# A change to a kernel

A Trainium2 kernel in raw Bass. Each change is traced through the code before it is run; then its result is given, and at the end why.

## The inputs

From the reference program:

~~~python
D_MODEL = 2048
BATCH = 1
SEQ = 256
DEPTH = 2
CHUNK = 64
EPS = 1e-6
D_POOL = D_MODEL // 2
POOL_WINDOWS = (2, 4, 8, 16)
N_POOL_GROUPS = len(POOL_WINDOWS)
POOL_GROUP = D_POOL // N_POOL_GROUPS
D_CONV = D_MODEL // 2
CONV_K = 31
D_AB_IN = D_POOL + 2 * D_CONV
D_SHORT = D_MODEL
SHORT_K = 3
D_FF = 4 * D_MODEL
N_EVEN = (DEPTH + 1) // 2
N_ODD = DEPTH // 2
DEPTH_2 = 1
N_ATT_HEADS = 8
HEAD_DIM = 128
ATT_WIDTH = N_ATT_HEADS * HEAD_DIM
MOBA_BLOCK = 256
MOBA_TOPK = 3
Q_CHUNK = 128
N_SGU_GROUPS = 8
SGU_GROUP_DIM = 128
SGU_WIDTH = N_SGU_GROUPS * SGU_GROUP_DIM
SGU_CHUNK = 128
IN_SPLITS = (ATT_WIDTH, ATT_WIDTH, ATT_WIDTH, ATT_WIDTH,
             SGU_WIDTH, SGU_WIDTH, SGU_WIDTH,
             D_MODEL, D_MODEL)
IN_WIDTH = 4 * ATT_WIDTH + 3 * SGU_WIDTH + 2 * D_MODEL
NEG_INF = -1e30
_drawn_inputs = setup_inputs
def setup_inputs(seed=0):
    out = dict(first_inputs(seed))
    for name, value in second_inputs(seed + 1).items():
        if name != "x":
            out[name + "_2"] = value
    return out
def setup_inputs(seed=0):
    import zlib
    import numpy as np
    out = dict(_drawn_inputs(seed))
    spreads = {}
    factors = {'ffn_pre_g': 2.84,
     'ffn_post_g': 3.299,
     'conv_ln_g': 4.443,
     'conv_ln_b': 5.141,
     'norm_g_2': 8.0,
     'q_norm_g_2': 30.011,
     'k_norm_g_2': 30.722,
     'sgu_norm_g_2': 27.69,
     'b_spatial_2': 5.959}
    for name, (base, spread) in spreads.items():
        noise = np.random.default_rng([zlib.crc32(name.encode()), seed]).standard_normal(out[name].shape)
        drawn = base * np.exp(spread * noise) if base else spread * noise
        out[name] = __import__('jax').numpy.asarray(drawn.astype(out[name].dtype))
    for name, factor in factors.items():
        out[name] = (out[name] * factor).astype(out[name].dtype)
    return out
~~~

## The kernel

This version passes the check below. Parts that the changes do not touch are left out, as marked.

~~~python
import numpy as np
import concourse.bass as bass
from concourse import mybir
from concourse.alu_op_type import AluOpType as ALU
from collections import namedtuple
from contextlib import ExitStack
F32 = mybir.dt.float32
F32R = mybir.dt.float32r
ACT = mybir.ActivationFunctionType
AXIS = mybir.AxisListType
P = 128
TOK = 256
NT = TOK // P
D = 2048
CH = 512
GK = CH // P
NG = D // CH
# ... lines 18 to 31 left out
W_ATT = HEADS * HD
RAW_SLOTS = 3
SPLIT_SLOTS = 6
# ... lines 35 to 38 left out
TURN_STEPS = 8
# ... lines 40 to 60 left out
C_L0, C_M0, C_L1, C_M1, C_L2 = 0, 14, 62, 78, 126
N_CHUNKS = 160
# ... lines 63 to 66 left out
def chunk_table(t):
    table = [None] * N_CHUNKS
    def put(c, w, row0, nk, col0, buf, group0, halves, by_token=False):
# ... lines 70 to 91 left out
        for k, part in enumerate((1, 2, 0)):
# ... lines 93 to 96 left out
    for r, (part, j) in enumerate(((0, 0), (0, 1), (1, 0), (1, 1), (2, 0), (2, 1), (3, 0), (3, 1), (5, 0), (5, 1),
                                   (4, 0), (6, 0), (4, 1), (6, 1))):
        put(C_L2 + r, w, 0, 16, part * W_ATT + j * CH, "A", 0, pre(4))
    for n in range(NG):
        r = C_L2 + 14 + 4 * n
        put(r, w, 0, 16, 7 * W_ATT + n * CH, "A", 0, pre(4))
        put(r + 1, w, 0, 16, 7 * W_ATT + D + n * CH, "A", 0, pre(4))
        put(r + 2, t["w_proj_a_2"][0], 0, 8, n * CH, "B", 0, lambda g: ("ao", g))
        put(r + 3, t["w_proj_b_2"][0], 0, 8, n * CH, "B", 2, lambda g: ("zb", g - 2))
        put(C_L2 + 30 + n, t["w_out_2"][0], 0, 16, n * CH, "A", 0, lambda g: ("merged", g), n == NG - 1)
    return table
ATT_TASKS = []
for _h in range(HEADS + 1):
    ATT_TASKS += [("scores", _h)] * (_h < HEADS) + [("turn", _h - 1)] * (_h > 0)
    ATT_TASKS += [("exp", _h)] * (_h < HEADS) + [("values", _h - 1)] * (_h > 0)
ATT_RATE = 0.76
def att_tasks(r, i):
# ... lines 114 to 120 stand in the diff
DVE_TAPS = []
for _b in (0, 2, 4, 6):
    DVE_TAPS += [(_b, _k) for _k in range(CONV_K)] + [(_b, "join")]
DVE_TAPS += [(7, _k) for _k in range(EARLY_TAPS, CONV_K)] + [(7, "join0"), (7, "join1")]
# ... lines 125 to 141 left out
def turn_order():
    two = range(2)
# ... lines 144 to 162 left out
    for r in range(8, 14):
        for i in range(8):
            if (r, i) in ((11, 1), (13, 1)):
                yield from [("sgu", (r - 11) // 2, tt) for tt in two]
            if (r, i) == (12, 3):
                yield from [("zb", 0, h) for h in two]
            for task, h in att_tasks(r, i):
                if task == "scores":
                    yield ("sc", h)
                elif task == "turn":
                    yield ("pt", h)
                elif task == "values":
                    yield ("av", h)
    yield from [("zb", 1, h) for h in two]
# ... lines 177 to 184 stand in the diff
        if key[0] not in by_vector or key[1] not in by_vector[key[0]]:
            yield key
class Signal:
    def __init__(self, sem, keys):
        self.sem, self.at, self.said = sem, {k: n + 1 for n, k in enumerate(keys)}, 0
    def of(self, *key):
        return self.at[key]
# ... lines 192 to 195 left out
def build(nc, t):
    ctx = ExitStack()
    with ctx:
        def sbuf(name, cols, dt=F32):
            return ctx.enter_context(nc.sbuf_tensor(name, [P, cols], dt))[:, :]
        def semaphore(name):
            return ctx.enter_context(nc.semaphore(name))
        def signal(name, keys):
            return Signal(semaphore(name), list(keys))
# ... lines 205 to 207 left out
        SEQ = []
        for first, end in zip(STAGE[:-1], STAGE[1:]):
            rest = first
            if first > 0:
                for half in range(2):
                    SEQ += [(c, 4 * half + i) for c in (first, first + 1) for i in range(4)]
                rest = first + 2
# ... lines 215 to 222 left out
        STEPS = len(SEQ)
        POS = {step: s for s, step in enumerate(SEQ)}
        S0 = [POS[c, 0] for c in range(N_CHUNKS)] + [STEPS]
        S_END = [POS[c, n_steps[c] - 1] + 1 for c in range(N_CHUNKS)]
# ... lines 227 to 233 left out
        STEPS_PER_LOAD = GK // STEP_K
# ... lines 235 to 251 left out
        halves = {}
# ... lines 253 to 262 left out
        conv_in = conv_in_flat.rearrange("p (b t) -> p b t", b=8)
# ... lines 264 to 278 left out
        vg = conv_in_flat[:, 0:NT * W_ATT].rearrange("p (t c) -> p t c", t=NT)
        h_T = conv_out_flat[:, 0:GK * TOK].rearrange("p (k t) -> p k t", k=GK)
        side_T = [v.rearrange("p (k t) -> p k t", k=GK) for v in (conv_in_flat[:, 0:GK * TOK], conv_in_flat[:, GK * TOK:2 * GK * TOK],
# ... lines 282 to 287 left out
        merged = acc
# ... lines 289 to 300 left out
        hi_made, lo_made, step_done = semaphore("hi_made"), semaphore("lo_made"), semaphore("step_done")
# ... lines 302 to 309 left out
        gain_loaded, ws_loaded, sgu_loaded, out_written = (
            semaphore(n) for n in ("gain_loaded", "ws_loaded", "sgu_loaded", "out_written"))
        tiles = range(NT)
        two = range(2)
# ... lines 314 to 334 left out
        CAST = [k for k in turn_order() if k[0] in ("pre", "mix", "silu", "h", "bg", "ao", "zb", "merged")]
        tile0_done = signal("tile0_done", [(c,) for c in by_token])
        aux_filled = signal("aux_filled", aux)
# ... lines 338 to 340 left out
        hi_cast = signal("hi_cast", CAST)
# ... lines 342 to 355 left out
        dve_took = signal("dve_took", [(c, tt) for c in range(N_CHUNKS) if evicted_by(c) == "DVE" for tt in tiles])
        lo_cast = signal("lo_cast", CAST)
# ... lines 358 to 361 left out
        total_made = signal("total_made", [k for k in ROOTS if k[0] == "ln"] +
                            [("post", p, tt) for p in range(4) for tt in tiles] + [k for k in ROOTS if k[0] in ("qk", "vb")])
# ... lines 364 to 369 left out
        tap_done = signal("tap_done", DVE_TAPS)
        turned = signal("turned", [(l, b, j) for l in two for b in range(NB) for j in two])
        c_turned = signal("c_turned", [(j,) for j in range(NG)])
        b_turned = signal("b_turned", [(j,) for j in range(NG - 1)])
# ... lines 374 to 380 stand in the diff
        aff_made = signal("aff_made", [(j, h) for j in two for h in two])
        silu_made = signal("silu_made", [(j, h) for j in two for h in two])
        short_made = signal("short_made", [(j, k, 2 * h + b) for j in range(NG) for h in two for k in range(SHORT_K) for b in two])
        y_made = signal("y_made", [(j, h) for j in range(NG) for h in two])
        normed = signal("normed", [("qk", r) for r in range(4)] + [("vb", j) for j in two])
# ... lines 386 to 393 left out
        out_made = dve_took
# ... lines 395 to 397 left out
        root_made = signal("root_made", ROOTS)
        tap_added = signal("tap_added", POOL_ADDS)
        gained = signal("gained", [(p, n, tt) for p in range(4) for n in range(NG) for tt in tiles])
# ... lines 401 to 408 stand in the diff
                    p, n = FINISH.index(f), f.index(c)
                    return sum_made.sem, sum_made.of(p, n, tt)
            took = act_took if evicted_by(c) == "ACT" else dve_took
            return took.sem, took.of(c, tt)
        def aux_done(key):
            kind = key[0]
            if kind == "first":
                return par_made.sem, par_made.of("first")
            if kind == "rows":
                return par_made.sem, par_made.of("rows", 3)
            if kind in ("pre", "mix", "zb", "merged"):
                return lo_cast.sem, lo_cast.of(*key)
# ... lines 421 to 423 left out
            if kind in said:
                return said[kind].sem, said[kind].of(*key[1:])
# ... lines 426 to 438 left out
        def z_done(key):
            kind, rest = key[0], key[1:]
            if kind == "rows":
                return aux_filled.sem, aux_filled.of("rows")
            if kind == "v":
                return aux_filled.sem, aux_filled.of("vg", *rest)
            if kind == "c":
                return c_turned.sem, c_turned.of(*rest)
            if kind == "b" and rest[0] < NG - 1:
                return b_turned.sem, b_turned.of(*rest)
            if kind == "ws":
# ... lines 450 to 455 stand in the diff
            if kind in by_pe:
                return aux_filled.sem, aux_filled.of(by_pe[kind], *rest, 1)
            if kind == "n":
                return aux_filled.sem, aux_filled.of("silu", 1, 1)
            if kind == "vb_tmp":
                return total_made.sem, total_made.of("vb", *rest)
            if kind == "gelu":
                return gelu_made.sem, gelu_made.of(*rest)
            if kind == "zb_tmp":
                return zb_gated.sem, zb_gated.of(*rest, 1)
            if kind == "ga":
                return dve_took.sem, dve_took.of(C_L2 + 16 + 4 * rest[0], 1)
            return merged_added.sem, merged_added.of(*rest, 1)
        def z_slot(*key):
            return Z_N[key] % Z_SLOTS
# ... lines 471 to 489 left out
        def wait_chunk(e, c, tt):
            if chunks[c].by_token and tt == 0:
                e.wait_ge(tile0_done.sem, tile0_done.of(c))
            else:
                e.wait_ge(step_done, S_END[c])
# ... lines 495 to 592 left out
                    sem, value = z_free("ws")
# ... lines 594 to 626 left out
        def raw_step(s):
            n, part = divmod(s, STEPS_PER_LOAD)
            return w_raw[:, n % RAW_SLOTS, part * STEP_K * CH:(part + 1) * STEP_K * CH]
        def split_hi_rows(e, s, k):
            part = slice(k * CH, (k + 1) * CH)
            e.wait_ge(rows_loaded[STEP_K * s + k], 16)
            e.activation(w_hi[:, s, part], raw_step(s)[:, part], ACT.Copy).then_inc(half_hi if k == 0 else hi_made, 1)
        def split_hi(e, s):
# ... lines 635 to 638 left out
            n, part = divmod(s, STEPS_PER_LOAD)
# ... lines 640 to 644 left out
        def split_lo_rows(e, s, k):
            slot, part = s % SPLIT_SLOTS, slice(k * CH, (k + 1) * CH)
# ... lines 647 to 660 left out
        def step_matmuls(e, c, i, which, done, between=None):
            ch, s = chunks[c], POS[c, i]
            hi, lo = halves[ch.buf]
            slot, n = s % SPLIT_SLOTS, n_steps[c]
            for k in range(STEP_K):
# ... lines 666 to 673 left out
                for tt in which:
                    tok = slice(tt * P, (tt + 1) * P)
# ... lines 676 to 706 left out
        def pe_program(e):
# ... lines 708 to 713 left out
            def turn(src, *key, parts=two):
                for h in parts:
                    view = aux_begin(*key, h).rearrange("p (k t) -> p k t", k=2)
                    for k in two:
                        for tt in tiles:
                            f = (2 * h + k) * P
                            ins = e.transpose(view[:, k, tt * P:(tt + 1) * P], src(tt, slice(f, f + P)), ident)
                    ins.then_inc(aux_filled(*key, h), 1)
# ... lines 722 to 758 left out
            def turn_z(slot, *key):
                turn(lambda tt, f: z[:, slot, tt, f], *key)
# ... lines 761 to 780 left out
            for c, i in matmul_steps(e, 0):
# ... lines 782 to 789 left out
                if 1 <= c <= 4 and i == 2:
                    q = c - 1
                    e.wait_ge(dve_took.sem, dve_took.of(q, 1))
# ... lines 793 to 796 left out
                    ins.then_inc(aux_filled("vg", q), 1)
# ... lines 798 to 801 left out
                if (c, i) == (8, 2):
                    e.wait_ge(tap_done.sem, tap_done.of(*DVE_TAPS[-1]))
                    e.wait_ge(tap_added.sem, tap_added.of(*POOL_ADDS[-1]))
                    for tt in tiles:
                        for h in two:
# ... lines 807 to 809 left out
                            ins.then_inc(aux_filled("ln", tt, h), 1)
# ... lines 811 to 817 left out
            for c, i in matmul_steps(e, 2):
                j, part = divmod(c - C_L1, 3)
# ... lines 820 to 827 left out
            for c, i in matmul_steps(e, 4):
                r = c - C_L2
                if r == 1 and i in (0, 2):
                    turn_x(4, 2 + i // 2)
                if (r, i) in ((11, 1), (13, 1)):
# ... lines 833 to 835 left out
                    for tt in tiles:
                        b4 = aux_begin("sgu", j, tt)
                        for k in range(HPC):
                            g = HPC * j + k
# ... lines 840 to 855 stand in the diff
            e.wait_ge(act_took.sem, act_took.of(4 + j, 1))
            e.wait_ge(band_made, 8)
            u = z_slot("u", j)
            for h in two:
                g = 2 * j + h
                view = aux_begin("win", j, h).rearrange("p (k t) -> p k t", k=2)
                for k in two:
                    f = slice((2 * h + k) * P, (2 * h + k + 1) * P)
                    e.matmul(view[:, k, :], z[:, u, 0, f], band0[:, g, :], start=True, stop=False)
                    ins = e.matmul(view[:, k, P:], z[:, u, 1, f], band1[:, g, :], start=False, stop=True)
                ins.then_inc(aux_filled("win", j, h), 1)
        def mix_pooled(e, aux_begin, j):
            e.wait_ge(pool_w_loaded, 16)
            pooled = z_flat[z_slot("p", j)].rearrange("p (c t) -> p c t", c=GK)
            for h in two:
# ... lines 871 to 877 left out
                ins.then_inc(aux_filled("mix", j, h), 1)
# ... lines 879 to 883 left out
        def pe_attention(e, aux_begin, task, h):
            if task == "scores":
# ... lines 886 to 888 left out
                e.matmul(ps[:, TOK:3 * P], q_T[:, h, 0:P], k_T[:, h, 0:P], start=True,
                         stop=True).then_inc(aux_filled("sc", h), 1)
            elif task == "turn":
# ... lines 892 to 895 left out
                ins.then_inc(aux_filled("pt", h), 1)
            elif task == "values":
                b4 = aux_begin("av", h)
                e.wait_ge(probs_made.sem, probs_made.of(h))
                e.wait_ge(act_took.sem, act_took.of(C_L2 + 5, 1))
# ... lines 901 to 905 left out
        def act_program(e):
# ... lines 907 to 950 left out
            def hi_plain(buf, group, *key):
                for h in two:
                    view = aux_bank(*key, h).rearrange("p (k t) -> p k t", k=2)
                    kt = GK * group + 2 * h
                    e.wait_ge(aux_filled.sem, aux_filled.of(*key, h))
                    e.activation(halves[buf][0][:, kt:kt + 2, :], view, ACT.Copy).then_inc(hi_cast(*key, h), 1)
# ... lines 957 to 1030 left out
                    e.wait_ge(aux_filled.sem, aux_filled.of("vg", q))
# ... lines 1032 to 1059 left out
            for c, i in split_steps(e, 2, split_hi, at):
                j, part = divmod(c - C_L1, 3)
# ... lines 1062 to 1071 left out
                if (c, i) in GATED_AT:
                    j = GATED_AT.index((c, i)) + 1
                    for h in two:
                        kt = GK * (j - 1) + 2 * h
                        e.wait_ge(y_made.sem, y_made.of(j - 1, h))
                        e.activation(halves["B"][0][:, kt:kt + 2, :], short_out[:, 2 * h:2 * h + 2, :],
                                     ACT.Copy).then_inc(hi_cast("bg", j - 1, h), 1)
# ... lines 1079 to 1081 left out
            for c, i in split_steps(e, 4, split_hi, at):
                r = c - C_L2
                if i == n_steps[c] - 1:
                    if r < 4:
                        to_z(c, ACT.Copy, "qk", r)
                        act_square(e, z[:, z_slot("qk", r), :, :], (act_took.sem, act_took.of(c, 1)), "qk", r)
# ... lines 1088 to 1091 left out
                    elif r < 8:
                        j = r - 6
                        act_sigmoids(e, r, lambda tt: att[:, tt, j * CH:(j + 1) * CH],
                                     (lo_cast.sem, lo_cast.of("pre", 4, NG - 1, 1)))
                    elif r < 10:
                        j = r - 8
                        act_gelu(e, r, vg[:, :, j * CH:(j + 1) * CH], (short_made.sem, short_made.of(NG - 1, SHORT_K - 1, GK - 1)))
# ... lines 1099 to 1105 left out
                    elif r < 30 and (r - 14) % 4 < 2:
                        n, part = divmod(r - 14, 4)
                        to_z(c, ACT.Sigmoid, ("ga", "gb")[part], n)
                early(4, c, i)
                for q in range(4):
                    if since(c, i, C_L2 + q) == sum(QK_TURNS[q]):
                        dst, name = ((q_T, "q_g"), (k_T, "k_g"))[q // 2]
                        for h in two:
# ... lines 1114 to 1116 left out
                            e.activation(out, out, ACT.Copy, scale=par_col(name, 0)).then_inc(qk_made(q, h), 1)
                if r in (9, 10, 11, 13) and i == 0:
                    s = z_slot("gelu", r - 1)
                    e.wait_ge(cubic_made.sem, cubic_made.of(r - 1, 1))
                    e.activation(z[:, s, :, :], z[:, s, :, :], ACT.Sigmoid,
                                 scale=float(GELU_B)).then_inc(sigmoid_made("gelu", r - 1), 1)
# ... lines 1123 to 1131 stand in the diff
                            e.wait_ge(bias_made.sem, bias_made.of(h))
                            ins = e.activation(part, part, ACT.Exp, bias=cols(2, "bias", h)[:, n:n + 1], scale=SCALE,
                                               accum_out=cols(2, "total", h)[:, n:n + 1])
                        ins.then_inc(exp_made(h), 1)
                    elif task == "turn":
                        e.wait_ge(aux_filled.sem, aux_filled.of("pt", h))
                        if h > 0:
                            e.wait_ge(aux_filled.sem, aux_filled.of("av", h - 1))
                        e.activation(probs_T[:, 0:3 * P], aux_bank("pt", h)[:, 0:3 * P], ACT.Copy).then_inc(probs_made(h), 1)
                if (r, i) in AO_AT:
                    j = AO_AT.index((r, i))
                    e.wait_ge(ao_turned.sem, ao_turned.of(j))
                    for h in two:
                        kt = GK * j + 2 * h
                        e.activation(halves["B"][0][:, kt:kt + 2, :], side_T[j][:, 2 * h:2 * h + 2, :],
# ... lines 1147 to 1161 stand in the diff
            s = z_slot("v", q)
            e.wait_ge(root_made.sem, root_made.of("pre", 0))
            free = z_free("v", q)
# ... lines 1165 to 1171 left out
        def act_tap(e, b, k):
            src, w = conv_in[:, b, k:k + TOK], par_col(COL_CONV, 8 * k + b)
            if k == 0:
                e.wait_ge(conv_fed.sem, conv_fed.of("vg", b // 2))
# ... lines 1176 to 1201 left out
        def act_silu(e, j):
# ... lines 1203 to 1206 left out
            for h in two:
                kt = GK * (2 + j) + 2 * h
                e.wait_ge(silu_made.sem, silu_made.of(j, h))
                e.activation(halves["B"][0][:, kt:kt + 2, :], silu_parts(h)[0], ACT.Copy).then_inc(hi_cast("silu", j, h), 1)
# ... lines 1211 to 1241 left out
                    e.wait_ge(total_made.sem, total_made.of("qk", j - 1))
# ... lines 1243 to 1263 left out
        def dve_program(e):
# ... lines 1265 to 1268 left out
            def lo_scaled(buf, kt, gains, *key):
                hi, lo = halves[buf]
# ... lines 1271 to 1282 left out
            def turn_last(p, n):
                if n == 0:
                    e.wait_ge(x_made.sem, x_made.of(p - 1, NG - 1, 1))
                tok = slice(32 * n, 32 * n + 32)
                for q in range(4):
                    feat = slice(32 * q, 32 * q + 32)
# ... lines 1289 to 1292 left out
            def lo_turned(p):
                hi, lo = halves["A"]
# ... lines 1295 to 1300 left out
            def lo_part(p, g, tt, h):
                hi, lo = halves["A"]
                e.wait_ge(hi_cast.sem, hi_cast.of("pre", p, g, tt, h))
                for k in two:
                    kt, tok = GK * g + 2 * h + k, slice(tt * P, (tt + 1) * P)
# ... lines 1306 to 1311 left out
            def lo_begun(h, k):
                hi, lo = halves["A"]
# ... lines 1314 to 1317 left out
            def lo_plain(buf, group, *key):
                hi, lo = halves[buf]
                for h in two:
                    kt = GK * group + 2 * h
                    e.wait_ge(hi_cast.sem, hi_cast.of(*key, h))
                    e.tensor_tensor(lo[:, kt:kt + 2, :], aux_bank(*key, h).rearrange("p (k t) -> p k t", k=2),
                                    hi[:, kt:kt + 2, :].bitcast(F32), ALU.subtract).then_inc(lo_cast(*key, h), 1)
# ... lines 1325 to 1338 left out
            def first_parts(p, tt):
                rest = cols(1, "rest", p, tt)
# ... lines 1341 to 1433 left out
            for c, i in split_steps(e, 2, split_lo, at):
                j, part = divmod(c - C_L1, 3)
# ... lines 1436 to 1470 left out
            for c, i in split_steps(e, 4, split_lo, at):
                r = c - C_L2
                if i == n_steps[c] - 1:
# ... lines 1474 to 1483 left out
                    if r in (8, 9, 10, 12):
# ... lines 1485 to 1487 left out
                        e.tensor_scalar(w, w, GELU_A, 1.0, ALU.mult, ALU.add).then_inc(cubic_made(r, 0), 1)
# ... lines 1489 to 1491 left out
                for q in range(4):
                    if since(c, i, C_L2 + q) == 0:
                        dve_head_sums(e, mean, "qk", q)
                    if since(c, i, C_L2 + q) == 2:
                        dve_head_scale(e, z[:, z_slot("qk", q), :, :], "qk", q)
                if r in (9, 10, 11, 13) and i == 1:
                    out = vg[:, :, (r - 9) * CH:(r - 8) * CH] if r < 11 else z[:, z_slot("ub", (r - 11) // 2), :, :]
                    e.wait_ge(sigmoid_made.sem, sigmoid_made.of("gelu", r - 1))
                    e.tensor_tensor(out, out, z[:, z_slot("gelu", r - 1), :, :], ALU.mult).then_inc(gelu_made(r - 1), 1)
                    if r >= 11:
                        dve_sgu(e, (r - 11) // 2)
                if r in (9, 10) and i == 2:
# ... lines 1504 to 1512 stand in the diff
                if 0 <= n < TURN_STEPS:
                    if n == 0:
                        e.wait_ge(ws_kept.sem, ws_kept.of())
                    raw = z_flat[z_slot("ws")].rearrange("p (g c) -> p g c", g=HEADS)
                    for m in range(2 * n, 2 * n + 2):
                        there, here = (slice(32 * q, 32 * q + 32) for q in divmod(m, 4))
# ... lines 1519 to 1521 left out
                for q in range(4):
                    first_step, steps = QK_TURNS[q]
                    n = since(c, i, C_L2 + q) - first_step
                    if 0 <= n < steps:
                        if n == 0:
                            e.wait_ge(normed.sem, normed.of("qk", q))
                        first = HPC * (q % 2)
                        ins = turn_blocks(e, z[:, z_slot("qk", q), :, :], (q_T, k_T)[q // 2][:, first:first + HPC, :], n, steps)
                        if n == steps - 1:
                            ins.then_inc(qk_turned(q), 1)
                for j, (last, steps) in enumerate((((14, 1), 8), ((15, 7), 10))):
                    n = POS[c, i] - (S0[C_L2 + last[0]] + last[1] + 1 - steps)
                    if 0 <= n < steps:
                        if n == 0:
                            e.wait_ge(o_made.sem, o_made.of(HPC * j + HPC - 1, 1))
                            e.wait_ge(aux_filled.sem, aux_filled.of("sgu", 1, 1))
                        ins = turn_blocks(e, att[:, :, j * CH:(j + 1) * CH], side_T[j], n, steps)
                        if n == steps - 1:
                            ins.then_inc(ao_turned(j), 1)
                if (r, i) in AO_AT:
                    j = AO_AT.index((r, i))
                    for h in two:
                        kt = GK * j + 2 * h
                        e.wait_ge(hi_cast.sem, hi_cast.of("ao", j, h))
                        e.tensor_tensor(halves["B"][1][:, kt:kt + 2, :], side_T[j][:, 2 * h:2 * h + 2, :],
                                        halves["B"][0][:, kt:kt + 2, :].bitcast(F32),
                                        ALU.subtract).then_inc(lo_cast("ao", j, h), 1)
                for g in range(NG - 1):
                    n = POS[c, i] - S0[C_L2 + 18 + 4 * g] - 2
                    if 0 <= n < TURN_STEPS:
                        if n == 0:
                            e.wait_ge(merged_added.sem, merged_added.of(g, 1))
                            e.wait_ge(hi_cast.sem, hi_cast.of("ao", 1, 1))
# ... lines 1555 to 1571 stand in the diff
                part = x[:, 1, D - CH + h * CH // 2:D - CH + (h + 1) * CH // 2]
                ins = e.tensor_tensor(part, main_bank(N_CHUNKS - 1, 1)[:, h * CH // 2:(h + 1) * CH // 2], part, ALU.add)
                ins.then_inc(last_half if h == 0 else dve_took(N_CHUNKS - 1, 1), 1)
        def dve_gate(e, q):
            s = z_slot("v", q)
            for tt in tiles:
                e.wait_ge(gate_made.sem, gate_made.of(q, tt))
                e.scalar_tensor_tensor(z[:, s, tt, 0:QUARTER], main_bank(q, tt)[:, 0:QUARTER], rs(0)[:, tt:tt + 1],
                                       z[:, s, tt, QUARTER:], ALU.mult, ALU.mult).then_inc(dve_took(q, tt), 1)
        def dve_tap(e, b, k):
            out, n = conv_out[:, b, :], tap_done.of(b, k)
            if k == "join":
                e.wait_ge(tap_done.sem, tap_done.of(b, CONV_K - 1))
                e.tensor_tensor(out, tap_sums[1], out, ALU.add).then_inc(tap_done(b, k), 1)
                return
            if b == 7 and k in ("join0", "join1"):
                part = int(k == "join1")
                e.wait_ge(tap_done.sem, n - 1)
                e.wait_ge(tap_added.sem, tap_added.of(7, "join"))
                e.tensor_tensor(out, tap_sums[part], out, ALU.add).then_inc(tap_done(b, k), 1)
# ... lines 1592 to 1594 left out
            if k == first:
                e.wait_ge(conv_fed.sem, conv_fed.of("vg", b // 2))
            if k < first + 2 and b > 0:
                e.wait_ge(tap_done.sem, tap_done.of(b - 2 if b < 7 else 6, "join"))
            if k == 0:
                e.tensor_scalar(sums, src, w, par_col("conv_b", b), ALU.mult, ALU.add).then_inc(tap_done(b, k), 1)
            elif k < first + 2:
                e.tensor_scalar(sums, src, w, None, ALU.mult).then_inc(tap_done(b, k), 1)
            else:
                e.wait_ge(tap_done.sem, tap_done.of(b, k - 2))
                e.scalar_tensor_tensor(out if b < 7 and k == CONV_K - 1 else sums, src, w, sums, ALU.mult,
                                       ALU.add).then_inc(tap_done(b, k), 1)
        def dve_norm(e, mean):
            def stats(tt, h):
                e.wait_ge(aux_filled.sem, aux_filled.of("ln", tt, h))
# ... lines 1610 to 1646 left out
                e.tensor_tensor(halves["B"][1][:, kt:kt + 2, :], silu_parts(h)[0], halves["B"][0][:, kt:kt + 2, :].bitcast(F32),
                                ALU.subtract).then_inc(lo_cast("silu", j, h), 1)
        def turn_blocks(e, src, dst, n, steps=TURN_STEPS):
            for m in range(16 * n // steps, 16 * (n + 1) // steps):
                tok, feat = (slice(32 * q, 32 * q + 32) for q in divmod(m, 4))
                ins = e.transpose(dst[feat, :, :].rearrange("p k (t c) -> p t k c", t=NT)[:, :, :, tok],
                                  src[tok, :, :].rearrange("p t (k c) -> p t k c", k=GK)[:, :, :, feat])
            return ins
# ... lines 1655 to 1663 left out
        def dve_mlp(e, at, finish_last, early, layer):
            p = 1 + 2 * layer
            for c, i in split_steps(e, p, split_lo, at):
# ... lines 1667 to 1679 left out
                for b in range(NB):
                    for j in two:
# ... lines 1682 to 1684 left out
                        if n == TURN_STEPS:
                            for h in two:
                                kt = GK * ((2 * b + j) % NG) + 2 * h
                                e.wait_ge(hi_cast.sem, hi_cast.of("h", layer, b, j, h))
                                e.tensor_tensor(halves["B"][1][:, kt:kt + 2, :], h_T[:, 2 * h:2 * h + 2, :],
                                                halves["B"][0][:, kt:kt + 2, :].bitcast(F32),
                                                ALU.subtract).then_inc(lo_cast("h", layer, b, j, h), 1)
        def short_conv(e, j, h):
            if h == 0:
                e.wait_ge(lo_cast.sem, lo_cast.of("bg", j - 1, 1) if j > 0 else lo_cast.of("h", 0, NB - 1, 1, 1))
                e.wait_ge(set_up.sem, set_up.of("spad"))
                e.wait_ge(c_turned.sem, c_turned.of(j))
            for k in range(SHORT_K):
                for b in (2 * h, 2 * h + 1):
# ... lines 1699 to 1702 left out
                    else:
                        e.wait_ge(short_made.sem, short_made.of(j, k - 1, b))
                        e.scalar_tensor_tensor(out, src, w, out, ALU.mult, ALU.add).then_inc(short_made(j, k, b), 1)
        def gate_short(e, j):
            for h in two:
# ... lines 1708 to 1712 left out
                else:
                    e.wait_ge(aux_filled.sem, aux_filled.of("bg", j, h))
                    gate = aux_bank("bg", j, h).rearrange("p (k t) -> p k t", k=2)
                e.tensor_tensor(y, gate, y, ALU.mult).then_inc(y_made(j, h), 1)
            for h in two:
                kt = GK * j + 2 * h
                e.wait_ge(hi_cast.sem, hi_cast.of("bg", j, h))
                e.tensor_tensor(halves["B"][1][:, kt:kt + 2, :], short_out[:, 2 * h:2 * h + 2, :],
                                halves["B"][0][:, kt:kt + 2, :].bitcast(F32), ALU.subtract).then_inc(lo_cast("bg", j, h), 1)
        def dve_times(e, r, out):
            for tt in tiles:
                e.wait_ge(sigmoid_made.sem, sigmoid_made.of(r, tt))
                e.scalar_tensor_tensor(out(tt), main_bank(C_L2 + r, tt), rs(4)[:, tt:tt + 1], out(tt), ALU.mult,
                                       ALU.mult).then_inc(dve_took(C_L2 + r, tt), 1)
        def dve_proj(e, r):
            n, part = divmod(r - 14, 4)
            c = C_L2 + r
            s = z_slot(("ga", "gb")[part - 2], n)
            for tt in tiles:
                out = merged[:, tt, n * CH:(n + 1) * CH]
                wait_chunk(e, c, tt)
                e.wait_ge(act_took.sem, act_took.of(c - 2, tt))
                if part == 2:
                    e.wait_ge(aux_filled.sem, aux_filled.of("sc", HEADS - 1))
# ... lines 1737 to 1742 stand in the diff
            wait_chunk(e, c, tt)
            e.tensor_tensor(x[:, tt, sl], main_bank(c, tt), x[:, tt, sl], ALU.add).then_inc(dve_took(c, tt), 1)
        def dve_head_sums(e, mean, kind, j):
            sums = cols(NT * HPC, "headsums", kind, j)
            e.wait_ge(square_made.sem, square_made.of(kind, j))
            e.reduce_sum(sums.rearrange("p (t h) -> p t h", t=NT),
                         (qk_squares if kind == "qk" else z[:, z_slot("vb_tmp", j), :, :]).rearrange(
                             "p t (h c) -> p t h c", h=HPC),
                         axis=AXIS.X).then_inc(total_made(kind, j), 1)
            e.wait_ge(total_made.sem, total_made.of(kind, j))
            mean(sums, HD, kind, j)
        def dve_head_scale(e, src, kind, j):
            factors = cols(NT * HPC, "root", kind, j)
            e.wait_ge(root_made.sem, root_made.of(kind, j))
# ... lines 1757 to 1760 left out
            ins.then_inc(normed(kind, j), 1)
        def dve_sgu(e, j):
            u = z_slot("ub", j)
            e.wait_ge(gelu_made.sem, gelu_made.of(10 + 2 * j))
            for tt in tiles:
                b4 = aux_bank("sgu", j, tt)
                e.wait_ge(aux_filled.sem, aux_filled.of("sgu", j, tt))
# ... lines 1768 to 1772 left out
        def dve_attention(e, task, h):
            s = scores[:, h % 2, :]
            parts = (s[:, TOK:3 * P], s[:, 0:TOK])
            if task == "scores":
                top = cols(2, "top", h)
                e.wait_ge(set_up.sem, set_up.of("mask2"))
                e.wait_ge(aux_filled.sem, aux_filled.of("sc", h))
                if h >= 2:
                    e.wait_ge(aux_filled.sem, aux_filled.of("pt", h - 2))
                e.tensor_tensor(s, aux_bank("sc", h)[:, 0:3 * P], mask, ALU.add).then_inc(masked(h), 1)
# ... lines 1783 to 1797 left out
        def pool_program(e):
# ... lines 1799 to 1831 left out
            for g, w in enumerate(WINDOWS):
                for v, width, edge in ((band0[:, g, :], TOK, True), (band1[:, g, :], P, False)):
# ... lines 1834 to 1837 left out
                    if edge:
                        for tok in range(w - 1):
                            e.memset(v[:, tok:tok + 1], 1.0 / (tok + 1)).then_inc(band_steps, 1)
# ... lines 1841 to 1850 left out
                    e.tensor_tensor(v[:, 0:P], v[:, 0:P], ident, ALU.subtract).then_inc(band_made, 1)
# ... lines 1852 to 1860 left out
            e.wait_ge(lo_cast.sem, lo_cast.of("silu", 1, 1))
# ... lines 1862 to 1872 left out
            for j in two:
                root(NT * HPC, "root", "vb", j)
                row = sgu_row.unsqueeze(1).to_broadcast([P, HPC, HD])
                e.wait_ge(normed.sem, normed.of("vb", j))
                for tt in tiles:
                    v3 = vg[:, tt, j * CH:(j + 1) * CH].rearrange("p (h c) -> p h c", h=HPC)
                    e.tensor_tensor(v3, v3, row, ALU.mult).then_inc(vg_made(j, tt), 1)
            for j in two:
                u, s = z_slot("ub", j), z_slot("zb_tmp", j)
                for tt in tiles:
# ... lines 1883 to 1889 stand in the diff
                    e.wait_ge(dve_took.sem, dve_took.of(C_L2 + 17 + 4 * n, tt))
                    e.tensor_tensor(out, out, z[:, s, tt, :], ALU.add).then_inc(merged_added(n, tt), 1)
        band_steps = semaphore("band_steps")
        def pool_add(e, b, m):
# ... lines 1894 to 1896 left out
            if m == "join":
                e.tensor_tensor(out, out, odd_taps, ALU.add).then_inc(tap_added(b, m), 1)
# ... lines 1899 to 1901 left out
            if (b, 2 * m + 1) in ACT_TAPS:
                both = conv_out[:, b:9:8 - b, :]
                e.tensor_tensor(both, both, taps.rearrange("p (k t) -> p k t", k=2), ALU.add).then_inc(tap_added(b, m), 1)
            else:
                e.tensor_tensor(out, out, taps[:, 0:TOK], ALU.add).then_inc(tap_added(b, m), 1)
# ... lines 1907 to 1947 left out
~~~

## The check

Each version is built for the chip and then run in the instruction-level simulator with its race detector on. The run must end, and the outputs must be finite and agree with the reference within bounds. A version can fail by a data race, a semaphore race, a deadlock, NaN or inf, wrong values, a read of memory that it has not written, or a refusal by the build. The simulator fills memory that was never written with NaN and refuses most reads of bytes that still belong to an earlier tile.

## Change 1, to the kernel above

~~~diff
--- before.py
+++ after.py
@@ -114,7 +114,7 @@
     step = 8 * (r - 8) + i
     return ATT_TASKS[int(ATT_RATE * step):int(ATT_RATE * (step + 1))] if 8 <= r < 14 else []
 AO_AT = [(14, 4), (16, 0)]
-MERGED_AT = [(28, 1), (28, 3), (29, 1), (30, 1)]
+MERGED_AT = [(28, 1), (28, 3), (29, 1), (30, 3)]
 QK_TURNS = [(3, 6), (5, 6), (3, 5), (3, 5)]
 GATED_AT = [(C_L1 + 4, 3), (C_L1 + 7, 3), (C_L1 + 10, 3), (C_L1 + 12, 2)]
 EARLY_TAPS = 21
@@ -177,8 +177,8 @@
     yield from [("ao", j, h) for j in two for h in two]
     yield from [("merged", g, h) for g in range(NG) for h in two]
 def small_banks():
-    by_vector = {"h": range(2), "cu": range(NG), "bg": range(NG - 1), "qk": range(4), "ws": range(2), "ao": range(2),
-                 "merged": range(NG - 1)}
+    by_vector = {"h": range(2), "cu": range(NG), "bg": range(NG - 1), "qk": range(4), "ws": range(2), "zb": range(1), "ao": range(2),
+                 "merged": range(NG)}
     for key in turn_order():
         if key[0] == "pre" and key[1] > 0 and key[2:] == (NG - 1, 1):
             continue
@@ -374,7 +374,7 @@
         qk_turned = signal("qk_turned", [(r,) for r in range(4)])
         ws_turned = signal("ws_turned", [()])
         ao_turned = signal("ao_turned", [(h,) for h in two])
-        merged_turned = signal("merged_turned", [(g,) for g in range(NG - 1)])
+        merged_turned = signal("merged_turned", [(g,) for g in range(NG)])
         ln_bias = signal("ln_bias", [(tt,) for tt in tiles])
         ln_stats = signal("ln_stats", [(tt, h) for tt in tiles for h in two])
         ln_made = signal("ln_made", [(tt, h) for tt in tiles for h in two])
@@ -401,8 +401,10 @@
         squared = signal("squared", [(l, b, j, tt) for l in two for b in range(NB) for j in two for tt in tiles])
         ws_kept = signal("ws_kept", [()])
         vg_made = signal("vg_made", [(j, tt) for j in two for tt in tiles])
+        zb_turned = signal("zb_turned", [()])
         zb_gated = signal("zb_gated", [(j, tt) for j in two for tt in tiles])
-        merged_added = signal("merged_added", [(n, tt) for n in range(NG) for tt in tiles])
+        merged_added = signal("merged_added", [(n, tt) for n in range(NG - 1) for tt in tiles])
+        last_added = signal("last_added", [(tt,) for tt in tiles])
         def taken(c, tt):
             for f in FINISH:
                 if c in f:
@@ -450,6 +452,8 @@
                 return ws_turned.sem, ws_turned.of()
             if kind == "qk":
                 return qk_turned.sem, qk_turned.of(*rest)
+            if kind == "ub" and rest[0] == 0:
+                return zb_turned.sem, zb_turned.of()
             by_pe = {"u": "win", "p": "mix", "b": "bg", "ub": "zb"}
             if kind == "h":
                 return turned.sem, turned.of(*rest)
@@ -840,16 +844,11 @@
                             ins = e.matmul(b4[:, k * HD:(k + 1) * HD], ws_T[:, g, :], vg[:, tt, g * HD:(g + 1) * HD],
                                            start=True, stop=True)
                         ins.then_inc(aux_filled("sgu", j, tt), 1)
-                if (r, i) in ((12, 3), (14, 1)):
-                    j = (r - 12) // 2
-                    e.wait_ge(zb_gated.sem, zb_gated.of(j, 1))
-                    turn_z(z_slot("ub", j), "zb", j)
+                if (r, i) == (14, 1):
+                    e.wait_ge(zb_gated.sem, zb_gated.of(1, 1))
+                    turn_z(z_slot("ub", 1), "zb", 1)
                 for task, h in att_tasks(r, i):
                     pe_attention(e, aux_begin, task, h)
-                if (r, i) == MERGED_AT[NG - 1]:
-                    g = NG - 1
-                    e.wait_ge(merged_added.sem, merged_added.of(g, 1))
-                    turn(lambda tt, f: merged[:, tt, g * CH + f.start:g * CH + f.stop], "merged", g)
             held_steps(N_CHUNKS - 1, (0,))
             held_steps(N_CHUNKS - 1, (1,), step_done)
         def windows(e, aux_begin, j):
@@ -1123,9 +1122,14 @@
                 if r in (9, 10) and i == 1:
                     j = r - 9
                     act_square(e, vg[:, :, j * CH:(j + 1) * CH], (gelu_made.sem, gelu_made.of(r - 1)), "vb", j)
-                if (r, i) in ((12, 3), (14, 1)):
-                    j = (r - 12) // 2
-                    hi_plain("B", 2 + j, "zb", j)
+                if (r, i) == (13, 1):
+                    e.wait_ge(zb_turned.sem, zb_turned.of())
+                    for h in two:
+                        for k in range(2 * h, 2 * h + 2):
+                            ins = e.activation(by_tile(halves["B"][0][:, 2 * GK + k, :]), vg[:, :, k * P:(k + 1) * P], ACT.Copy)
+                        ins.then_inc(hi_cast("zb", 0, h), 1)
+                if (r, i) == (14, 1):
+                    hi_plain("B", 3, "zb", 1)
                 for task, h in att_tasks(r, i):
                     if task == "exp":
                         for n, part in enumerate((scores[:, h % 2, TOK:3 * P], scores[:, h % 2, 0:TOK])):
@@ -1147,15 +1151,14 @@
                                      ACT.Copy).then_inc(hi_cast("ao", j, h), 1)
                 if (r, i) in MERGED_AT:
                     g = MERGED_AT.index((r, i))
-                    if g == NG - 1:
-                        hi_plain("A", g, "merged", g)
-                    else:
-                        e.wait_ge(merged_turned.sem, merged_turned.of(g))
-                        e.wait_ge(step_done, S_END[C_L2 + 27])
-                        for h in two:
-                            kt = GK * g + 2 * h
-                            e.activation(halves["A"][0][:, kt:kt + 2, :], side_T[g][:, 2 * h:2 * h + 2, :],
-                                         ACT.Copy).then_inc(hi_cast("merged", g, h), 1)
+                    e.wait_ge(merged_turned.sem, merged_turned.of(g))
+                    e.wait_ge(step_done, S_END[C_L2 + 27])
+                    for h in two:
+                        kt = GK * g + 2 * h
+                        e.activation(halves["A"][0][:, kt:kt + 2, :], side_T[g % 3][:, 2 * h:2 * h + 2, :],
+                                     ACT.Copy).then_inc(hi_cast("merged", g, h), 1)
+        def by_tile(v):
+            return v.rearrange("p (t c) -> p t c", t=NT)
         def layer_of(c):
             return 0 if c < C_M0 else 1 if c < C_L1 else 2 if c < C_M1 else 3 if c < C_L2 else 4
         def act_gate(e, q):
@@ -1504,9 +1507,27 @@
                     dve_head_sums(e, mean, "vb", r - 9)
                 if r in (9, 10) and i == 4:
                     dve_head_scale(e, vg[:, :, (r - 9) * CH:(r - 8) * CH], "vb", r - 9)
-                if (r, i) in ((12, 3), (14, 1)):
-                    j = (r - 12) // 2
-                    lo_plain("B", 2 + j, "zb", j)
+                n = POS[c, i] - S0[C_L2 + 12] - 4
+                if 0 <= n < 3:
+                    if n == 0:
+                        e.wait_ge(zb_gated.sem, zb_gated.of(0, 1))
+                        e.wait_ge(aux_filled.sem, aux_filled.of("sgu", 0, 1))
+                    for m in range(16 * n // 3, 16 * (n + 1) // 3):
+                        tok, feat = (slice(32 * q, 32 * q + 32) for q in divmod(m, 4))
+                        ins = e.transpose(vg[feat, :, 0:CH].rearrange("p t (k c) -> p t k c", k=GK)[:, :, :, tok],
+                                          z[tok, z_slot("ub", 0), :, :].rearrange("p t (k c) -> p t k c", k=GK)[:, :, :, feat])
+                    if n == 2:
+                        ins.then_inc(zb_turned(), 1)
+                if (r, i) == (13, 1):
+                    hi, lo = halves["B"]
+                    for h in two:
+                        e.wait_ge(hi_cast.sem, hi_cast.of("zb", 0, h))
+                        for k in range(2 * h, 2 * h + 2):
+                            ins = e.tensor_tensor(by_tile(lo[:, 2 * GK + k, :]), vg[:, :, k * P:(k + 1) * P],
+                                                  by_tile(hi[:, 2 * GK + k, :].bitcast(F32)), ALU.subtract)
+                        ins.then_inc(lo_cast("zb", 0, h), 1)
+                if (r, i) == (14, 1):
+                    lo_plain("B", 3, "zb", 1)
                 for task, h in att_tasks(r, i):
                     dve_attention(e, task, h)
                 n = POS[c, i] - S0[C_L2 + 6]
@@ -1555,17 +1576,22 @@
                         ins = turn_blocks(e, merged[:, :, g * CH:(g + 1) * CH], side_T[g], n)
                         if n == TURN_STEPS - 1:
                             ins.then_inc(merged_turned(g), 1)
+                if r == 30 and i < 3:
+                    g = NG - 1
+                    if i == 0:
+                        for tt in tiles:
+                            e.wait_ge(last_added.sem, last_added.of(tt))
+                    ins = turn_blocks(e, merged[:, :, g * CH:], side_T[0], i, 3)
+                    if i == 2:
+                        ins.then_inc(merged_turned(g), 1)
                 if (r, i) in MERGED_AT:
                     g = MERGED_AT.index((r, i))
-                    if g == NG - 1:
-                        lo_plain("A", g, "merged", g)
-                    else:
-                        for h in two:
-                            kt = GK * g + 2 * h
-                            e.wait_ge(hi_cast.sem, hi_cast.of("merged", g, h))
-                            e.tensor_tensor(halves["A"][1][:, kt:kt + 2, :], side_T[g][:, 2 * h:2 * h + 2, :],
-                                            halves["A"][0][:, kt:kt + 2, :].bitcast(F32),
-                                            ALU.subtract).then_inc(lo_cast("merged", g, h), 1)
+                    for h in two:
+                        kt = GK * g + 2 * h
+                        e.wait_ge(hi_cast.sem, hi_cast.of("merged", g, h))
+                        e.tensor_tensor(halves["A"][1][:, kt:kt + 2, :], side_T[g % 3][:, 2 * h:2 * h + 2, :],
+                                        halves["A"][0][:, kt:kt + 2, :].bitcast(F32),
+                                        ALU.subtract).then_inc(lo_cast("merged", g, h), 1)
             dve_out(e, N_CHUNKS - 1, 0)
             wait_chunk(e, N_CHUNKS - 1, 1)
             for h in two:
@@ -1737,6 +1763,11 @@
                     e.tensor_tensor(out, main_bank(c, tt), z[:, s, tt, :], ALU.mult).then_inc(dve_took(c, tt), 1)
                 else:
                     e.tensor_tensor(z[:, s, tt, :], main_bank(c, tt), z[:, s, tt, :], ALU.mult).then_inc(dve_took(c, tt), 1)
+            if part == 3 and n == NG - 1:
+                for tt in tiles:
+                    out = merged[:, tt, n * CH:]
+                    e.wait_ge(dve_took.sem, dve_took.of(c, tt))
+                    e.tensor_tensor(out, out, z[:, s, tt, :], ALU.add).then_inc(last_added(tt), 1)
         def dve_out(e, c, tt):
             g = c - C_L2 - 30
             sl = slice(g * CH, (g + 1) * CH)
@@ -1883,7 +1914,7 @@
                     e.wait_ge(sgu_made.sem, sgu_made.of(j, tt))
                     e.wait_ge(dve_took.sem, dve_took.of(C_L2 + 11 + 2 * j, tt))
                     e.tensor_tensor(z[:, u, tt, :], z[:, u, tt, :], z[:, s, tt, :], ALU.mult).then_inc(zb_gated(j, tt), 1)
-            for n in range(NG):
+            for n in range(NG - 1):
                 s = z_slot("gb", n)
                 for tt in tiles:
                     out = merged[:, tt, n * CH:(n + 1) * CH]
~~~

### Trace

1. Hunks in order.
- `MERGED_AT[3]` moves from (30, 1) to (30, 3).
- `by_vector` gains "zb" 0 and "merged" 3, so four keys leave the `aux` list and the PSUM aux bank rotation.
- `merged_turned` grows to 4 keys.
- New semaphores `zb_turned` and `last_added`; `merged_added` shrinks to n = 0..2.
- `z_done` sends ("ub", 0) to `zb_turned`.
- TensorE: the zb 0 and merged 3 transposes go.
- ScalarE: zb 0 hi cast at (13, 1) from `vg[:, :, 0:512]`; merged 3 hi cast from `side_T[0]`; `by_tile` added.
- VectorE: zb 0 transposes into `vg`, lo cast at (13, 1), merged 3 turn during r = 30, lo cast from `side_T[g % 3]`, the last add in `dve_proj`.
- GpSimd: the merge loop runs n = 0..2.

2. zb 0 transpose timing. `n = POS[c, i] - S0[C_L2 + 12] - 4`. Chunk r = 12 has 16/2 = 8 steps, so n = 0, 1, 2 falls on (12, 4), (12, 5), (12, 6). The m ranges are 0..4, 5..9, 10..15: all 16 blocks once. `zb_turned` is incremented on the last block. Six operands are not needed per block; each is [32, 2, 4, 32] from `z[tok, slot]` to `vg[feat, :, 0:CH]`.

3. Are the values laid out right? Block (tok q, feat q') puts z[tok, t, 128k + feat] at vg[feat, t, 128k + tok]. The cast takes `vg[:, :, k*P:(k+1)*P]`, [128, 2, 128], into `by_tile(hi[:, 8 + k, :])`, where column 128t + tok is the token. That is the layout `turn_blocks` produces with "p k (t c) -> p t k c". K tiles 8..11 are what `group0` = 2 with `("zb", g - 2)` asks for. Correct.

4. Does anyone still use `vg[:, :, 0:512]` at (12, 4)? Writers: ScalarE's copy in `act_gelu` at (8, 7), the gelu product at (9, 1), the head scale (9, 4), GpSimd's row multiply (`vg_made`). Readers: VectorE's cubic product at (8, 7), TensorE's sgu 0 matmul at (11, 1), and ScalarE's square, which `dve_head_sums` already waited for. VectorE waits `aux_filled.of("sgu", 0, 1)`. TensorE's own wait before the sgu matmuls is left out, but `normed` precedes GpSimd's multiply, and `sgu_made` follows the matmul. GpSimd's j = 1 multiply and the sgu 1 matmuls use columns 512:1024 only.

5. Who writes over it before the casts finish? `vg` is flat 0:2048 and `side_T[0]` is flat 0:1024, which holds tile 0 of zb 0; `side_T[1]` holds tile 1. The ao 0 turn has last = (14, 1) and 8 steps, so it starts at S0[C_L2+14] - 6, namely (13, 2). The casts are at (13, 1). VectorE there waits `hi_cast.of("zb", 0, h)` for both h, so ScalarE's reads are complete. VectorE's own subtract precedes its transposes by a step in program order, with an intervening lo split, and a later write follows the earlier read in a strict FIFO whose next op starts after the pipe empties. The ao 1 turn comes later still. The closest edge in the change, but it holds.

6. Overwriting `halves["B"]` group 2: the earlier readers are TensorE matmuls of the previous layer and VectorE's own lo subtract there. ScalarE waits `zb_turned`; VectorE before it waited for sgu 0, which TensorE issued in layer 4. Matmuls complete in order per the Trainium skill's TensorE page, so the old reads are finished.

7. Cast counts. `CAST` filters `turn_order()`, where zb 0 stands inside r = 12, then zb 1, ao, merged. ScalarE and VectorE now do (13, 1), (14, 1), (14, 4), (16, 0): the same order, no other cast key between. `hi_cast` and `lo_cast` values hold.

8. Could (12, 4) to (13, 1) lock up? `zb_gated(0, 1)` needs `dve_took` of r = 11, taken at (11, 7), and `sgu_made(0, ·)` from (11, 1); both precede. GpSimd's earlier work for j = 1 needs `normed` vb 1 from (10, 4). ScalarE at (13, 1) needs VectorE at (12, 6) only. VectorE at (13, 1) needs sgu 1 from TensorE, whose splits for that step are already issued, then ScalarE at (13, 1). No cycle.

9. Aux rotation: with two keys removed, a later key waits for an occupant at the same distance in a shorter list, hence an equal or older one. Never stricter. `aux` is the list both `aux_filled` and, presumably, the bank index rest on; that definition is left out. TensorE fills zb 1 at (14, 1) after the r = 13 tasks, as listed. The merged keys were last, and their fills, reads and keys all disappear together.

10. Slot of ("ub", 0): the last reader is now VectorE's transpose, and `z_done` returns `zb_turned`. A next occupant written at a chunk's last step, (12, 7) or later, waits on (12, 6), which needs no later ScalarE step.

11. The last add. r = 14 + 12 + 3 = 29 gives part 3, n = 3. `out = merged[:, tt, 1536:]` was written at r = 28, the z slot by `dve_took(29, tt)`; `e.wait_ge(dve_took.sem, dve_took.of(c, tt))` covers both same-engine reads. The Trainium skill's VectorE page warns that a same-engine read after write needs such a wait; it is there. Chunk 29 has 4 steps, so this falls on (29, 3), if the omitted call stands where the other chunks' ends do. At (30, 0) both `last_added` values are awaited before the transposes.

12. `merged_added.of(3, 1)` no longer exists. `z_done(("gb", 3))` would look it up, but gb 3 is the last z key, so no successor asks. The turn loop uses g < 3. No other printed line names it; left-out lines cannot be judged.

13. `side_T[0]` at r = 30: its content merged 0 was cast at (28, 1), where VectorE waited `hi_cast` for both halves. Turn blocks 0..4, 5..9, 10..15 at i = 0, 1, 2; ScalarE casts at (30, 3) after `merged_turned.of(3)`; VectorE follows after `hi_cast`. `3 % 3` = 0 matches. The A buffer's group 3 was last read in chunk 27; `e.wait_ge(step_done, S_END[C_L2 + 27])` guards it.

14. Does TensorE starve? Group 3 of chunk 30 is first read at i = 6. Splits reach (30, 3) needing slots freed at S0[30] - 3, inside r = 29. No cycle.

15. Names and operands: `by_tile` is a build-level helper visible to both engines; `hi, lo` become locals of `dve_program`, and nested helpers bind their own. All new operands are SBUF, F32 or F32R, on VectorE or ScalarE, each tensor pair starting at partition 0. Two more semaphores; the total is not visible. Step 2's remark on operands carries no weight.

16. Nothing found fails. The riskiest access is the ao 0 transpose into `side_T[0]` over zb 0's staging in `vg`, closed by `e.wait_ge(hi_cast.sem, hi_cast.of("zb", 0, h))` at (13, 1), before (13, 2). The residue is unseen uses of `merged_added` or the aux list. The forecast is a pass.

Verdict before the run: it passes the check (chance of passing: 84 in 100).

### Result

The version failed with a data race.

~~~text
RaceCondition: Single-core race (core 0)
WRITE(conv_in) without proper synchronization with prior op READ(conv_in) which is DVE instruction #2355, but this WRITE is only synchronized with DVE instructions through #2346.
Prior Instruction I-8827 : DVE TensorTensor wait:S[hi_cast]>=139 out=[dt.float32r@B_lo_set+2048:[[4096, 128], [1, 256]]] in=[dt.float32@conv_in_set:[[2288, 128], [1024, 2], [1, 128]], dt.float32@B_hi_set+2048:[[4096, 128], [1, 256]]] op=AluOpType.subtract 
Current Instruction I-8840 : DVE StreamTranspose wait:S[aux_filled]>=105 out=[dt.float32@conv_in_set:[[2288, 32], [128, 2], [256, 4], [1, 32]]] in=[dt.float32@conv_out_set:[[2304, 32], [1024, 2], [128, 4], [1, 32]]] 
~~~

## Trying a fix

The prior instruction is VectorE's `zb` 0 subtract at (13, 1): output `B_lo_set+2048` is k tile 8, read from `vg` with tile step 1024 in `conv_in`, after `hi_cast` >= 139. The current one is the first ao 0 transpose at (13, 2), writing `side_T[0]` over the same bytes; its `aux_filled` >= 105 is TensorE's sgu 1, which does not depend on the subtract. VectorE's known completions end at #2346, before #2355. Step 5 trusted program order here, and `hi_cast` proves only ScalarE's reads. Staging `zb` 0 in `vg` set this off. VectorE must await its own last `zb` 0 subtract before the first `turn_blocks` into `side_T`. Placed in the shared loop, the wait also covers ao 1 over tile 1. The merged 3 turn already waits `last_added`, incremented after merged 0's subtracts.

~~~diff
--- before.py
+++ after.py
@@ -1557,4 +1557,5 @@
                             e.wait_ge(o_made.sem, o_made.of(HPC * j + HPC - 1, 1))
                             e.wait_ge(aux_filled.sem, aux_filled.of("sgu", 1, 1))
+                            e.wait_ge(lo_cast.sem, lo_cast.of("zb", 0, 1))
                         ins = turn_blocks(e, att[:, :, j * CH:(j + 1) * CH], side_T[j], n, steps)
                         if n == steps - 1:
~~~

`lo_cast.of("zb", 0, 1)` is incremented by the last of the four subtracts, issued one step earlier on VectorE, so the wait covers all four reads and cannot lock up. At j = 0, later `lo_cast` increments by VectorE come after the wait. No count, key or buffer changes. The remaining risk is a second fault hidden behind this one, in the merged 3 turn, the last add, or an unseen use of `merged_added`; each looks ordered by the printed waits. Chance of passing: 88 in 100.

The patched version passed the check.

The pass confirms that the added wait supplies the missing order, and that the forecast second fault does not show in this run; the patched version was not run on a chip. It cures the fault and gives up no part of the change. At j = 1 the same wait adds nothing, since the j = 0 wait already counted both halves. The printed lines show no other place to mend.

## Why change 1 failed

The rule comes from the message: program order on VectorE does not order a read and a later overwrite, so a wait or an explicit drain must. `lo_cast` is cumulative, so the count for h = 1 covers both halves. In the kernel before change 1, zb 0 was cast from a PSUM bank, so VectorE had no such read of these bytes.

On a chip, harm is unlikely (not run). The Trainium skill's PSUM page calls VectorE's queue strict FIFO, and its VectorE page measures only read-after-write staleness, gone after one intervening op. Here several lie between, so the wait formally cures the missing edge.

The trace in hindsight. Step 5 went wrong. It found the right pair and closed it with "a later write follows the earlier read in a strict FIFO whose next op starts after the pipe empties". That took start order for completion order, while the page it leans on calls the DRAIN a start-to-start gap. Printed code showed the standard wanted: `short_conv` waits for VectorE's own `lo_cast.of("bg", j - 1, 1)` at its start. Step 16 then named `hi_cast` as the closing line, though it covers only ScalarE's reads.

Step 13 left the same gap for merged 3 over merged 0 in `side_T[0]`: the `hi_cast` it cites says nothing of VectorE's subtract. That place is sound for another reason. VectorE waits on its own later `dve_took.of(c, tt)` of r = 29 and on `last_added`, which come after the subtract. The patched version keeps those lines unchanged.

To carry over. When staging data is moved into a buffer that the engine reading it later overwrites, look for an explicit drain of that engine, or a wait on a semaphore raised by that engine's own last read, by a later compute instruction on it, or by another engine's instruction that is itself ordered after that read. A wait on another engine's reads that are not ordered after it, or queue order alone between two compute instructions off TensorE, does not satisfy this race detector.
